# A change to a kernel

A Trainium2 kernel in raw Bass. Each change is traced through the code before it is run; then its result is given, and at the end why.

## The inputs

From the reference program:

~~~python
D_MODEL = 1024
BATCH = 1
SEQ = 1024
DEPTH = 2
DEC_BATCH = 8
DEC_SEQ = 8
PAST_LEN = 2048
PAGE_SIZE = 128
N_A_LAYERS = DEPTH // 2
N_B_LAYERS = DEPTH - N_A_LAYERS
A_HEADS = 8
A_DQK = D_MODEL // 16
A_DV = D_MODEL // A_HEADS
A_CHUNK = 64
A_F_BIAS_LO = 3.0
A_F_BIAS_HI = 6.0
B_HEADS = 8
B_D_NOPE = 128
B_D_ROPE = 64
B_D_V = 128
B_KV_RANK = D_MODEL // 4
B_Q_RANK = D_MODEL // 2
Q_BLOCK = 128
ROPE_THETA = 10000.0
ATTN_SCALE = (B_D_NOPE + B_D_ROPE) ** -0.5
N_EXPERTS = 16
N_GROUPS = 4
EXPERTS_PER_GROUP = N_EXPERTS // N_GROUPS
TOP_K = 2
D_EXPERT = D_MODEL // 2
MOE_BLOCK = 128
ALPHA = (2 * DEPTH) ** 0.25
BETA = (8 * DEPTH) ** -0.25
EPS = 1e-6
kernel_name = 'yoco_mlstm_mla_grouped_moe_decoder_step'
f32 = jnp.float32
~~~

The reference program's inputs, by name, type and shape:

~~~text
x_prompt: float32 [1, 1024, 1024]
x_sample: float32 [8, 8, 1024]
cache_latent: float32 [160, 128, 256]
cache_krope: float32 [160, 128, 64]
page_table: int32 [8, 16]
state_C: float32 [1, 8, 8, 64, 128]
state_n: float32 [1, 8, 8, 64]
state_m: float32 [1, 8, 8]
c_prompt: float32 [1, 1024]
c_sample: float32 [8, 1024]
ada_w: float32 [2, 1024, 6144]
ada_b: float32 [2, 6144]
ln_g: float32 [2, 2, 1024]
ln_b: float32 [2, 2, 1024]
a_w_in: float32 [1, 1024, 3088]
a_b_gates: float32 [1, 16]
a_norm_g: float32 [1, 1024]
a_w_out: float32 [1, 1024, 1024]
b_w_kv_a: float32 [1024, 320]
b_kv_norm_g: float32 [256]
b_w_uk: float32 [256, 8, 128]
b_w_uv: float32 [256, 8, 128]
b_w_dq: float32 [1, 1024, 512]
b_q_norm_g: float32 [1, 512]
b_w_uq: float32 [1, 512, 1536]
b_w_o: float32 [1, 1024, 1024]
router_w: float32 [1024, 16]
router_b: float32 [16]
e_w_gate: float32 [2, 16, 1024, 512]
e_w_up: float32 [2, 16, 1024, 512]
e_w_down: float32 [2, 16, 512, 1024]
~~~

## The kernel

This version passes the check below. Parts that the changes do not touch are left out, as marked.

~~~python
from contextlib import ExitStack
import math
import numpy as np
import concourse.bass as bass
from concourse import mybir
F32 = mybir.dt.float32
F32R = mybir.dt.float32r
I32 = mybir.dt.int32
ALU = mybir.AluOpType
ACT = mybir.ActivationFunctionType
AX = mybir.AxisListType.X
P = 128
D = 1024
KD = D // P
HALF = 512
# ... lines 16 to 18 left out
N = SEQ + NSAMP
PT = SEQ // P
TILES = PT + 1
H = 8
DK = 64
DV = 128
AUG = DV + 1
PAIRS = H // 2
# ... lines 27 to 43 left out
SHIFT1, SCALE1, GATE1, SHIFT2, SCALE2, GATE2 = range(6)
class Shared:
    pass
def rows_of(t):
    return NSAMP if t is TILES - 1 else P
def load_mods(eng, g, dst, layer, which, sample, sem):
    at = (layer * 6 + which) * D
    if not sample:
        eng.dma_start(dst[:, :], g.mods[0:1, at:at + D].broadcast_to([P, D])).then_inc(sem, 16)
    else:
        for b in range(BATCHES):
            src = g.mods[1 + b:2 + b, at:at + D].broadcast_to([STEPS, D])
            eng.dma_start(dst[b * STEPS:(b + 1) * STEPS, :], src).then_inc(sem, 16)
# ... lines 57 to 61 left out
        def sb(n, s, d=F32):
            return ctx.enter_context(nc.sbuf_tensor(f"in_{n}", s, d))
        def sem(n):
            return nc.alloc_semaphore(f"in_{n}")
# ... lines 66 to 74 left out
        wh, wl = sb("w_upper", [P, 2, KD, HALF], F32R), sb("w_lower", [P, 2, KD, HALF], F32R)
# ... lines 76 to 83 left out
        cT, ex, sc = sb("c", [P, KD * 9]), sb("c_exp", [P, KD * 9]), sb("c_silu", [P, KD * 9])
        aout, ab = moved[:, 0:HALF], moved[:, HALF:D]
        psT = ctx.enter_context(nc.psum_tensor("in_psT", [P, KD, P], F32))
        ps = ctx.enter_context(nc.psum_tensor("in_ps", [P, 3, HALF], F32))
        psG = ctx.enter_context(nc.psum_tensor("in_psG", [P, 2, HALF], F32))
        psA = ctx.enter_context(nc.psum_tensor("in_psA", [P, HALF], F32))
        s_gw, s_gh, s_T, s_xT, s_h, s_hh, s_hl, s_hi, s_lo, s_mm, s_ev, s_gm, s_ge, s_gt, s_gc = (sem(x) for x in (
            "gate_weights_loaded", "gate_upper", "x_turned", "xT_copied", "hT_ready", "hT_upper", "hT_lower", "w_upper",
            "w_lower", "tile_summed", "tile_out", "gates_summed", "gates_out", "gates_turned", "gates_copied"))
# ... lines 93 to 97 left out
        s_st = [sem("stored_even"), sem("stored_odd"), sem("stored_sample")]
        s_c, s_exp, s_silu = sem("c_loaded"), sem("c_exp"), sem("silu_ready")
        FIRST = 4
# ... lines 101 to 130 left out
        block = ctx.enter_context(nc.Block())
# ... lines 132 to 226 left out
        def _(po):
            po.dma_start(graw[:], g.a_w_in[:, A_IN:A_IN + GATES].rearrange("(k p) n -> p k n", p=P)).then_inc(s_gw, 16)
            for c in range(1, CHUNKS):
                with po.Fori(0, KD // 2) as i:
                    for par in range(2):
                        k = i * 2 + par
                        po.wait_ge(s_lo, KD * c + k + 1)
                        po.dma_start(raw[:, par, :], g.a_w_in[bass.ds(k * P, P), c * HALF:(c + 1) * HALF]
                                     ).then_inc(s_raw[par], 16)
        def upper(act, c, i, par):
            act.wait_ge(s_raw[par], 16 * (KD // 2) * (c - 1) + 16 * i + 16)
            nc.scalar.copy(wh[:, c % 2, bass.ds(i * 2 + par, 1), :].rearrange("p o n -> p (o n)"), raw[:, par, :]
                           ).then_inc(s_hi, 1)
        def lower(v, c, i, par):
            v.wait_ge(s_hi, KD * c + i * 2 + par + 1)
            at = (slice(None), c % 2, bass.ds(i * 2 + par, 1), slice(None))
            nc.vector.tensor_tensor(wl[at].rearrange("p o n -> p (o n)"), raw[:, par, :],
                                    wh[at].rearrange("p o n -> p (o n)").bitcast(F32), ALU.subtract).then_inc(s_lo, 1)
# ... lines 245 to 497 left out
            def turn(t):
                n = rows_of(t)
                pe.wait_ge(s_x[t if t < 2 else 2 if t < 4 else 3 if t < PT else 4], 16)
                if t:
                    pe.wait_ge(s_xT, t)
                for k in range(KD):
                    mm = T.transpose(psT[:, k, 0:n], g.x[0:n, t, k * P:(k + 1) * P], g.ident[0:n, 0:n])
                mm.then_inc(s_T, 1)
# ... lines 506 to 715 left out
def stage_mlstm(nc, g):
    ORDER = (0, PT) + tuple(range(1, PT))
    LAST = len(ORDER) - 1
    S = ORDER.index(PT)
    with nc.cleanup_on_exit(), ExitStack() as ctx:
        def sb(n, s, d=F32):
# ... lines 722 to 743 stand in the diff
        s_tc, s_E, s_Nc, s_Yc, s_byz, s_qzT, s_qzt = (sem(x) for x in (
            "qkT_ready", "exp_ready", "heads_kept", "y_kept", "by_batch", "by_batchT_ready", "by_batch_turned"))
        s_qs, s_kw, s_sel, s_sga, s_smask, s_zero = (sem(x) for x in (
            "queries_scaled", "keys_weighted", "exp_masked", "gate_scaled", "sample_masked", "gaps_zeroed"))
        s_P, s_C, s_mv, s_y, s_set = (sem(x) for x in ("weighted", "state_ready", "variance", "y_ready", "tables_set"))
        s_qk, s_mb, s_ib, s_sg = ([sem(f"{x}_loaded{z}") for z in range(2)] for x in ("qk", "M", "inter", "gate"))
# ... lines 750 to 755 stand in the diff
        def at(i):
# ... lines 757 to 772 left out
            return a.rearrange("p (a b) -> p a b", b=32)[:, :, 0:16]
# ... lines 774 to 780 stand in the diff
                t, s, sample = at(i)
                if not sample:
                    sp.dma_start(dst(slice(0, P)), src(slice(t * P, t * P + P))).then_inc(sems[s], 16)
                else:
                    for a in range(4):
                        sp.dma_start(dst(slice(32 * a, 32 * a + 16)), src(slice(t * P + 16 * a, t * P + 16 * a + 16))
# ... lines 787 to 820 left out
            sp.dma_start(Cs[:], g.state).then_inc(s_cs, 16)
            for i in range(2, LAST + 1):
                if i < LAST:
                    early(i + 1)
                late(i)
# ... lines 826 to 834 stand in the diff
        def _(pe):
            T = nc.tensor
            def turn(i):
# ... lines 838 to 886 left out
            def products(i):
# ... lines 888 to 900 left out
                def carried(h):
# ... lines 902 to 904 left out
                    else:
                        for z in range(4):
                            r = slice(32 * z, 32 * z + 16)
                            T.matmul(head_at(h, r), qzT[:, h, r], Cs[:, z, h, :], start=False, stop=True,
                                     skip_group_check=True)
# ... lines 910 to 921 left out
            def turn_y(i, a):
                t, s, _ = at(i)
                pe.wait_ge(s_y, i + 1)
                if 2 * i + a >= 1:
                    pe.wait_ge(s_Yc, 2 * i + a)
# ... lines 927 to 932 stand in the diff
                if i != S:
                    add(i)
                if i < LAST:
                    turn(i + 1)
                products(i)
                if sample_part(i) is not None:
                    add_sample(i)
                if i < LAST:
                    scores(i + 1)
                if i + 1 == S:
                    turn_by_batch()
# ... lines 944 to 952 stand in the diff
            G.memset(g.x[:, 3:7, :], 0.0)
# ... lines 954 to 987 left out
            def gate(i):
# ... lines 989 to 1007 left out
                G.tensor_tensor(r, r, w, ALU.mult)
                po.drain()
                po.wait_ge(s_sg[s], loads(i))
                if i >= 1:
# ... lines 1012 to 1017 stand in the diff
            po.wait_ge(s_mb[S % 2], turn_no(S))
            G.tensor_tensor(Mb[:, S % 2, :, 0:NSAMP], Mb[:, S % 2, :, 0:NSAMP],
                            g.lmask[:].unsqueeze(1).broadcast_to([P, H, NSAMP]), ALU.subtract).then_inc(s_smask, 1)
            keys(1)
            for i in range(LAST + 1):
                if i < LAST:
                    queries(i + 1)
                if i == 0:
# ... lines 1026 to 1034 stand in the diff
            def queries_keys(i):
                act.wait_ge(s_T, i + 1)
                if i >= 1:
                    act.wait_ge(s_qs, i)
                A.copy(qT[:], psT[:, 0, :].rearrange("p (a s) -> p a s", a=PAIRS))
# ... lines 1040 to 1042 left out
            def exponentials(i):
# ... lines 1044 to 1049 left out
                for h in range(H):
                    dst = sixteen(ex[:, s, h, :]) if sample else ex[:, s, h, :]
# ... lines 1052 to 1064 left out
            def keys_by_batch():
                act.wait_ge(s_kz, 1)
                act.wait_ge(s_kw, S + 1)
                for a in range(4):
                    r = slice(32 * a, 32 * a + 16)
                    for z in range(2):
                        A.activation(kwz[r, a, :, z, :], kw[r, S % 2, :].rearrange("p (h k) -> p h k", h=H), ACT.Copy,
                                     scale=g.zmask[r, z:z + 1])
                act.drain()
                act.sem_inc(s_kwz, 1)
            def keep(i):
                s = i % 2
                act.wait_ge(s_N, i + 1)
                if i >= 2:
# ... lines 1079 to 1085 stand in the diff
                t, s, sample = at(i)
                act.wait_ge(s_Y, 2 * i + a + 1)
                if sample:
                    A.copy(g.mixT[:, 4 * a:4 * a + 4, SEQ:N].rearrange("p k (a b) -> p k a b", b=16),
                           psY[:].rearrange("p k (a b) -> p k a b", b=32)[:, :, :, 0:16]).then_inc(s_Yc, 1)
                else:
                    A.copy(g.mixT[:, 4 * a:4 * a + 4, t * P:(t + 1) * P], psY[:]).then_inc(s_Yc, 1)
            def decay(i):
                z = sample_part(i)
                act.wait_ge(s_N, S + 1)
# ... lines 1096 to 1101 stand in the diff
            exponentials(1)
            for i in range(LAST + 1):
                if i < LAST:
                    queries_keys(i + 1)
                if i + 1 == S:
# ... lines 1107 to 1112 stand in the diff
                    for z in range(2):
                        A.copy(qzT[:, 4 * z:4 * z + 4, :], psU[:, z, :].rearrange("p (h t) -> p h t", h=4))
                    act.drain()
                    act.sem_inc(s_qzT, 1)
                if i + 2 <= LAST:
                    exponentials(i + 2)
                if i == S:
                    keys_by_batch()
# ... lines 1121 to 1129 stand in the diff
            V.tensor_scalar(kfac[:], g.factors[:, 2, :, :], DK ** -0.5, None, ALU.mult)
            V.memset(power[:], -0.5)
            V.memset(va[:, 0:2, :, DV:AUG], 1.0)
# ... lines 1133 to 1193 left out
            def leave(i):
                s = i % 2
                v.wait_ge(s_sga, i + 1)
                if i >= 2:
                    v.wait_ge(s_Y, 2 * (i - 1))
                for h in range(H):
                    V.scalar_tensor_tensor(out=y[:, s, h * DV:(h + 1) * DV], in0=num[:, s, h, 0:DV],
                                           scalar=mv[:, s, h, 0:1], in1=sga[:, h * DV:(h + 1) * DV],
# ... lines 1202 to 1220 stand in the diff
        def sem(n):
# ... lines 1222 to 1248 stand in the diff
        s_again = [sem(f"x_again{j}") for j in range(3)]
        s_sample = sem("sample_mods_loaded")
        s_st = [sem("h2_stored0"), sem("h2_stored1")]
        block = ctx.enter_context(nc.Block())
        PARTS = ((0, 1), (1, 4), (4, PT))
        @block.sync
        def _(sp):
            def again(j):
# ... lines 1257 to 1270 stand in the diff
            load_mods(sp, g, shift, layer, SHIFT2, False, s_ld)
            sp.wait_ge(s_rz, 1)
            sp.dma_start(rw[:, :, 0:E], g.router_w.rearrange("(k p) e -> p k e", p=P)).then_inc(s_rw, 16)
# ... lines 1274 to 1280 stand in the diff
                n = rows_of(t)
                sp.wait_ge(s_h2, t + 1)
                sp.dma_start(g.h2[t * P:t * P + n, :], h2[0:n, t % 2, :]).then_inc(s_st[t % 2], 16)
            sp.wait_ge(s_st[0], 16 * (PT // 2 + 1))
            sp.wait_ge(s_st[1], 16 * (PT // 2))
        @block.tensor
        def _(pe):
            T = nc.tensor
# ... lines 1289 to 1295 stand in the diff
                    if t == 0:
                        pe.wait_ge(s_lo, k + 1)
# ... lines 1298 to 1306 stand in the diff
                n = rows_of(t)
                pe.wait_ge(s_h2, t + 1)
                if t >= 1:
                    pe.wait_ge(s_hT, t)
                for k in range(KD):
                    mm = T.transpose(psT[:, k, 0:n], h2[0:n, t % 2, k * P:(k + 1) * P], g.ident[0:n, 0:n])
                mm.then_inc(s_T, 1)
            def logits(t):
# ... lines 1315 to 1324 left out
            def fold_logits(t):
                n = rows_of(t)
                pe.wait_ge(s_Rc, t + 1)
                if t >= 1:
                    pe.wait_ge(s_done, t)
# ... lines 1330 to 1356 stand in the diff
                act.wait_ge(s_var, t + 1)
                S.activation(sd[0:n, :], sd[0:n, :], ACT.Sqrt).then_inc(s_sd, 1)
            def copy_turned(t):
                n = rows_of(t)
                act.wait_ge(s_T, t + 1)
# ... lines 1362 to 1364 left out
            def logits_out(t):
                n = rows_of(t)
                act.wait_ge(s_L, t + 1)
                S.copy(g.logits[0:n, t, :], psL[0:n, 0:E]).then_inc(s_done, 1)
            def parts_out(t):
# ... lines 1370 to 1392 stand in the diff
            logits_out(LAST - 2)
            parts_out(LAST - 1)
            copy_turned(LAST)
            logits_out(LAST - 1)
            parts_out(LAST)
            logits_out(LAST)
        @block.vector
        def _(v):
# ... lines 1401 to 1411 left out
            def lower(t):
                n, par = rows_of(t), t % 2
                v.wait_ge(s_mh, t + 1)
                V.tensor_tensor(ml[:, par, :, 0:n], g.mixT[:, :, t * P:t * P + n], mh[:, par, :, 0:n].bitcast(F32),
# ... lines 1416 to 1427 stand in the diff
                v.drain()
# ... lines 1429 to 1445 left out
            def h2_of(t, source, factor, add, plus):
                n, o = rows_of(t), h2[0:rows_of(t), t % 2, :]
                if t >= 2:
                    v.wait_ge(s_st[t % 2], 16 * (t // 2))
                    v.wait_ge(s_T, t - 1)
# ... lines 1451 to 1466 stand in the diff
                    v.wait_ge(s_ld, 64)
                finish_x(t)
                h2_of(t, g.x[:, t, :], scale, shift, 1.0)
# ... lines 1470 to 1482 left out
def stage_experts(nc, g, layer):
    with nc.cleanup_on_exit(), ExitStack() as ctx:
        def sb(n, s, d=F32):
            return ctx.enter_context(nc.sbuf_tensor(f"e{layer}_{n}", s, d))
        def sem(n):
            return nc.alloc_semaphore(f"e{layer}_{n}")
        UNIT = KD * FE
        PIECES = 4
        PC = UNIT // PIECES
        raw = sb("raw", [P, 3, UNIT])
        wh = sb("wh", [P, 3, UNIT], F32R)
        routing_at = nc.sbuf_base + UNIT * 4
        wl = sb("wl", [P, 3, UNIT], F32R)
# ... lines 1496 to 1502 left out
        psG = ctx.enter_context(nc.psum_tensor(f"e{layer}_psG", [P, 2, FE], F32))
# ... lines 1504 to 1506 left out
        s_hi = [sem(f"upper_parts{z}") for z in range(3)]
        s_lo = [sem(f"lower_parts{z}") for z in range(3)]
# ... lines 1509 to 1511 left out
        s_silu, s_hid, s_ht, s_hh, s_hl, s_out, s_st, s_fill, s_end = (sem(n) for n in (
            "silu_ready", "hidden_ready", "hidden_turned", "hT_upper", "hT_lower", "y_out", "y_stored", "unused_filled", "passed"))
        s_ld, s_e, s_oh, s_cnt, s_hot, s_num, s_tab = (sem(x) for x in (
            "side_loaded", "exp_ready", "choices", "counted", "places_ready", "tokens_summed", "tables_ready"))
        block = ctx.enter_context(nc.Block())
# ... lines 1517 to 1681 left out
            def upper(z, b, pieces=range(PIECES)):
                act.wait_ge(s_raw[z], b * 16 + 16)
                for c in pieces:
                    S.copy(wh[:, z, c * PC:(c + 1) * PC], raw[:, z, c * PC:(c + 1) * PC]).then_inc(s_hi[z], 1)
# ... lines 1686 to 1759 left out
            def lower(z, b, pieces=range(PIECES)):
                for c in pieces:
                    v.wait_ge(s_hi[z], b * PIECES + PIECES + c + 1)
                    at = slice(c * PC, (c + 1) * PC)
                    V.tensor_tensor(wl[:, z, at], raw[:, z, at], wh[:, z, at].bitcast(F32), ALU.subtract
                                    ).then_inc(s_lo[z], 1)
# ... lines 1766 to 1956 left out
def stage_combine(nc, g, layer, last):
    with nc.cleanup_on_exit(), ExitStack() as ctx:
        def sb(n, s, d=F32):
            return ctx.enter_context(nc.sbuf_tensor(f"c{layer}_{n}", s, d))
        def sem(n):
            return nc.alloc_semaphore(f"c{layer}_{n}")
# ... lines 1963 to 1966 left out
        lg, lbS, gate = sb("lg", [P, D]), sb("lb_sample", [NSAMP, D]), sb("gate", [P, 2, D])
        lb33, both_rows, ones = sb("lb33", [33, D]), sb("lb_rows", [33, D], F32R), sb("ones33", [33, P], F32R)
        ya, yb = sb("ya", [P, RING, D]), sb("yb", [P, RING, D])
        psN = ctx.enter_context(nc.psum_tensor(f"c{layer}_psN", [P, 2, D], F32))
        s_zero, s_lb, s_lg, s_lbS, s_gate, s_gateS, s_row, s_low = (sem(x) for x in (
            "rows_zeroed", "lb_loaded", "lg_loaded", "lb_sample_loaded", "gate_loaded", "gate_sample_loaded",
            "lb_upper", "lb_lower"))
        s_first, s_both, s_mean, s_ss, s_dev, s_cen, s_rec, s_diag, s_mm, s_x, s_st = (sem(x) for x in (
            "first_weighted", "both_summed", "mean_ready", "squares_summed", "deviation", "centred", "reciprocal",
            "diagonal_ready", "scaled", "x_ready", "y_stored"))
        s_g = [sem(f"rows_gathered{r}") for r in range(RING)]
        block = ctx.enter_context(nc.Block())
# ... lines 1979 to 2129 left out
    LAST = TILES - 1
    with nc.cleanup_on_exit(), ExitStack() as ctx:
        def sb(n, s, d=F32):
            return ctx.enter_context(nc.sbuf_tensor(f"l_{n}", s, d))
        def sem(n):
            return nc.alloc_semaphore(f"l_{n}")
# ... lines 2136 to 2147 left out
        lg, lb, gate = sb("lg", [P, D]), sb("lb", [P, D]), sb("gate", [P, D])
        x_sample = gate[0:NSAMP, :]
        scale, shift = sb("scale", [P, D]), sb("shift", [P, D])
# ... lines 2151 to 2156 left out
        rows, feat, gain = sb("rows", [4 * KD, P]), sb("features", [P, 4, KD]), sb("gain", [P, KD])
# ... lines 2158 to 2161 left out
        psT = ctx.enter_context(nc.psum_tensor("l_psT", [P, KD, P], F32))
# ... lines 2163 to 2170 left out
        s_gate, s_gateS, s_ln, s_mods, s_side, s_wdq = (sem(x) for x in (
            "gate_loaded", "gate_sample_loaded", "norm_loaded", "mods_loaded", "side_loaded", "wdq_loaded"))
        s_first, s_gated, s_mid, s_var, s_dev, s_off, s_zn, s_h = (sem(x) for x in (
            "first_weighted", "gated", "y_used", "variance", "deviation", "offset_ready", "normalised_x",
            "h_ready"))
        s_g = [sem("rows_gathered0"), sem("rows_gathered1")]
        s_T, s_xh, s_xl, s_mm, s_ss, s_ms, s_root, s_nrm, s_post, s_out, s_cql, s_hT, s_hTc = (sem(x) for x in (
            "turned", "x_upper", "x_lower", "projected", "squares_summed", "mean_squares", "roots", "normalised",
            "latents_turned", "latents_out", "cq_lower", "h_turned", "h_copied"))
        s_st = [sem("rows_stored0"), sem("rows_stored1")]
        s_kept = [sem("x_kept0"), sem("x_kept1")]
        block = ctx.enter_context(nc.Block())
# ... lines 2183 to 2251 left out
            def turn(i, z):
                t, n = i, rows_of(i)
                pe.wait_ge(s_zn, i + 1)
                if i >= 1:
                    pe.wait_ge(s_xl, 2 * (i - 1) + z + 1)
                for k in range(4 * z, 4 * z + 4):
                    mm = T.transpose(psT[:, k, 0:n], g.x[0:n, t, k * P:(k + 1) * P], g.ident[0:n, 0:n])
                mm.then_inc(s_T, 1)
# ... lines 2260 to 2326 left out
            def upper(k):
                act.wait_ge(s_vec, 1)
                act.wait_ge(s_raw[k], 32)
                S.activation(whk[:, k, :], raw[:, k, 0:KVA], ACT.Copy, scale=feat[:, 0, k:k + 1])
                S.activation(whq[:, k, :], raw[:, k, KVA:], ACT.Copy, scale=gain[:, k:k + 1])
                act.drain()
                act.sem_inc(s_up, 1)
# ... lines 2334 to 2434 left out
            def lower(k):
                v.wait_ge(s_up, k + 1)
                V.scalar_tensor_tensor(out=wlk[:, k, :], in0=raw[:, k, 0:KVA], scalar=feat[:, 0, k:k + 1],
                                       in1=whk[:, k, :].bitcast(F32), op0=ALU.mult, op1=ALU.subtract)
                V.scalar_tensor_tensor(out=wlq[:, k, :], in0=raw[:, k, KVA:], scalar=gain[:, k:k + 1],
                                       in1=whq[:, k, :].bitcast(F32), op0=ALU.mult, op1=ALU.subtract)
                v.drain()
                v.sem_inc(s_low, 1)
# ... lines 2443 to 2572 left out
        def sb(n, s, d=F32):
            return ctx.enter_context(nc.sbuf_tensor(f"a_{n}", s, d))
        def sem(n):
            return nc.alloc_semaphore(f"a_{n}")
# ... lines 2577 to 2585 left out
        qn, kT = sb("qn", [P, SEQ]), sb("kT", [P, SEQ])
# ... lines 2587 to 2606 left out
        s_c, s_w, s_wh, s_wl, s_job, s_ja, s_jv, s_swap, s_qr, s_S, s_max, s_exp, s_nrm, s_T, s_pT, s_o, s_oa, s_ov = (
            sem(x) for x in (
                "trig_loaded", "weights_loaded", "wq_upper", "wq_lower", "job_summed", "jobs_out_act", "jobs_out_dve",
                "halves_swapped", "q_rope_ready", "scores", "maxima", "exp_ready", "weights_ready", "weights_turned",
                "pT_ready", "outputs_summed", "outputs_out", "outputs_added"))
# ... lines 2612 to 2616 left out
        s_ln = sem("norm_loaded")
# ... lines 2618 to 2622 left out
        block = ctx.enter_context(nc.Block())
# ... lines 2624 to 2851 left out
                def turn(t, i, c):
                    pe.wait_ge(s_nrm, h * TILE_COUNT + t + 1)
                    pe.wait_ge(s_pT, h * TILE_COUNT + t + 1)
                    for j in range(4 if i is None else i + 1):
                        mm = T.transpose(psP[:, j, :], pb[:, t % 2, j * P:(j + 1) * P], g.ident[:])
                    if c == 3:
                        mm = T.transpose(psP[0:STEPS, 4, :], pb[:, t % 2, HALF:HALF + STEPS], g.ident[:])
                    mm.then_inc(s_T, 1)
# ... lines 2860 to 3066 left out
            def lower(pair, par2):
                v.wait_ge(s_wh, pair * 2 + par2 + 1)
                V.tensor_tensor(wnl[:], wn[:], wnh[:].bitcast(F32), ALU.subtract).then_inc(s_wl, 1)
                if not par2:
                    v.wait_ge(s_wrh, pair + 1)
                    V.tensor_tensor(wrl[:], wr[:], wrh[:].bitcast(F32), ALU.subtract).then_inc(s_wrl, 1)
# ... lines 3073 to 3277 left out
def build(nc, ins, const, outs, stages=99):
    g = Shared()
    g.x_prompt = ins["x_prompt"]
    g.x_sample = ins["x_sample"]
# ... lines 3282 to 3288 left out
    g.a_norm_g = ins["a_norm_g"]
    g.a_w_out = ins["a_w_out"]
# ... lines 3291 to 3318 left out
    ctx = ExitStack()
    with ctx:
        def dram(n, s, d=F32):
            return nc.dram_tensor(n, s, d, kind="Internal").ap()
        def sb(n, s, d=F32):
            return ctx.enter_context(nc.sbuf_tensor(n, s, d))
# ... lines 3325 to 3348 left out
        g.logits = sb("logits", [P, TILES, E])
        g.weight = sb("weight", [P, 2, TILES])
# ... lines 3351 to 3354 left out
        with ExitStack() as gated:
            def gsb(n, s):
                return gated.enter_context(nc.sbuf_tensor(n, s, F32))
# ... lines 3358 to 3360 left out
            g.decay = gsb("decay", [P, PAIRS, PT])
# ... lines 3362 to 3372 stand in the diff
            stage_combine(nc, g, 0, True)
        g.mix_at = -(-nc.sbuf_base // 32) * 32
        with nc.sbuf_tensor("mixT1", [P, KD, N], F32) as g.mixT:
            with ExitStack() as attending:
                def asb(n, s):
                    return attending.enter_context(nc.sbuf_tensor(n, s, F32))
# ... lines 3379 to 3382 left out
                g.s_first = [attending.enter_context(nc.semaphore(f"first_weights{h}")) for h in range(H)]
# ... lines 3384 to 3396 left out
def kernel(**inputs):
# ... lines 3398 to 3416 left out
    Cs, ns = cs[None, ..., :DV], cs[None, ..., DV]
# ... lines 3418 to 3422 left out
~~~

## The check

Each version is built for the chip and then run in the instruction-level simulator with its race detector on. The run must end, and the outputs must be finite and agree with the reference within bounds. A version can fail by a data race, a semaphore race, a deadlock, NaN or inf, wrong values, a read of memory that it has not written, or a refusal by the build. The simulator fills memory that was never written with NaN and refuses most reads of bytes that still belong to an earlier tile.

## Change 1, to the kernel above

~~~diff
--- before.py
+++ after.py
@@ -722,22 +722,36 @@
             return ctx.enter_context(nc.sbuf_tensor(f"m_{n}", s, d))
         def sem(n):
             return nc.alloc_semaphore(f"m_{n}")
-        qk, va, sig = sb("qk", [P, 2, D]), sb("va", [P, 3, H, AUG]), sb("sig", [P, 2, D])
-        Mb, iB = sb("Mb", [P, 2, H, P]), sb("iB", [P, 2, PAIRS, P])
-        ex = sb("ex", [P, 2, H, P])
-        qT, kT, qsT = sb("qT", [P, PAIRS, P]), sb("kT", [P, PAIRS, P]), sb("qsT", [P, 2, PAIRS, P])
-        kw = sb("kw", [P, 2, H * DK])
+        va, sig = sb("va", [P, 3, H, AUG]), sb("sig", [P, 2, D])
         kfac = sb("kfac", [P, TILES, H])
-        C, Cs = sb("C", [P, 2, PAIRS, AUG]), sb("Cs", [P, 4, H, AUG])
+        C = sb("C", [P, 2, PAIRS, AUG])
         num, sga, y = sb("num", [P, 2, H, AUG]), sb("sga", [P, D]), sb("y", [P, 2, D])
         st, mv = sb("st", [P, H, 6]), sb("mv", [P, 2, H, 2])
         dn, inv = sb("dn", [P, H]), sb("inv", [P, 2, H])
         vr, rt, nw, power = sb("vr", [P, H]), sb("rt", [P, H]), sb("nw", [P, H]), sb("power", [P, H])
+        ng = sb("norm", [P, KD])
+        weights_at = [g.early_at + 2 * (KD - 1 - k) * D * 4 for k in range(KD)]
+        others_end = nc.sbuf_base
+        kw, qsT = sb("kw", [P, 2, H * DK]), sb("qsT", [P, 2, PAIRS, P])
+        ex = sb("ex", [P, 2, H, P])
+        ex_end = nc.sbuf_base
+        kT, qT = sb("kT", [P, PAIRS, P]), sb("qT", [P, PAIRS, P])
+        turned_end = nc.sbuf_base
+        iB, qk = sb("iB", [P, 2, PAIRS, P]), sb("qk", [P, 2, D])
+        qk_end = nc.sbuf_base
+        Mb = sb("Mb", [P, 2, H, P])
+        Mb_end = nc.sbuf_base
+        Cs = sb("Cs", [P, 4, H, AUG])
+        assert others_end <= weights_at[7] and ex_end <= weights_at[5]
+        assert turned_end <= weights_at[4] and qk_end <= weights_at[3] and Mb_end <= weights_at[2]
+        assert nc.sbuf_base <= weights_at[0]
+        land = [g.x[:, r, :] for r in (1, 7, 8, 2, 3, 4, 5, 6)]
+        wh, wl = ([g.o_w[:, KD - 1 - k, z, :] for k in range(KD)] for z in range(2))
         qz = g.x[:, 0, :].rearrange("p (h z k) -> p h z k", h=H, z=2)
         kwz = g.x[:, 3:7, :].rearrange("p a (h z k) -> p a h z k", h=H, z=2)
         qzT = g.x[:, 2, :].rearrange("p (h t) -> p h t", h=H)
-        psT = ctx.enter_context(nc.psum_tensor("m_psT", [P, 2, HALF], F32))
-        psN = ctx.enter_context(nc.psum_tensor("m_psN", [P, 3, HALF], F32))
+        psT, psN = (g.o_ps[:, a, :].rearrange("p (z n) -> p z n", z=2) for a in range(2))
+        psN2 = ctx.enter_context(nc.psum_tensor("m_psN2", [P, HALF], F32))
         psU = ctx.enter_context(nc.psum_tensor("m_psU", [P, 2, HALF], F32))
         psY = ctx.enter_context(nc.psum_tensor("m_psY", [P, 4, P], F32))
         s_T, s_S, s_N, s_U, s_Y = (sem(x) for x in ("turned", "scores", "heads_summed", "state_added", "y_turned"))
@@ -750,6 +764,9 @@
         s_va = [sem(f"values_loaded{z}") for z in range(3)]
         s_cs, s_st, s_dec = sem("state_loaded"), sem("states_stored"), sem("state_decayed")
         s_kz, s_kwz = sem("batch_keys_zeroed"), sem("keys_by_batch")
+        s_w = [sem(f"out_w_loaded{k}") for k in range(KD)]
+        s_ng, s_side, s_hi, s_lo, s_mh, s_ml, s_out = (sem(x) for x in (
+            "out_norm_loaded", "out_side_loaded", "out_w_upper", "out_w_lower", "mix_upper", "mix_lower", "tile_projected"))
         block = ctx.enter_context(nc.Block())
         def half(h):
             return slice(DK * (h % 2), DK * (h % 2) + DK)
@@ -774,7 +791,7 @@
         def head_at(h, rows=slice(0, P)):
             if h < 6:
                 return psN[rows, h % 2, (h // 2) * AUG:(h // 2 + 1) * AUG]
-            return psN[rows, 2, (h - 6) * AUG:(h - 5) * AUG]
+            return psN2[rows, (h - 6) * AUG:(h - 5) * AUG]
         @block.sync
         def _(sp):
             def rows(i, dst, src, sems):
@@ -826,9 +843,17 @@
                 if i == S + 6:
                     sp.wait_ge(s_C, parts_added(S + 4))
                     sp.dma_start(g.C_s, Cs[:]).then_inc(s_st, 16)
+                    sp.dma_start(ng[:], g.a_norm_g).then_inc(s_ng, 16)
+                    for k in range(3):
+                        sp.dma_start(land[k], g.a_w_out[k * P:(k + 1) * P, :]).then_inc(s_w[k], 16)
+            for k in range(3, KD):
+                sp.dma_start(land[k], g.a_w_out[k * P:(k + 1) * P, :]).then_inc(s_w[k], 16)
+            load_mods(sp, g, g.o_gate, 0, GATE1, False, s_side)
+            sp.dma_start(g.x[:, 0, :], g.x_prompt[0:P, :]).then_inc(s_side, 16)
             sp.wait_ge(s_C, parts_added(LAST))
             sp.dma_start(g.C_p, C[:, PT % 2, :, :]).then_inc(s_st, 16)
             sp.wait_ge(s_st, 32)
+            sp.wait_ge(s_side, 32)
         def loads(i):
             return turn_no(i) + (48 if i >= S and i % 2 == S % 2 else 0)
         @block.tensor
@@ -927,6 +952,26 @@
                 for k in range(4):
                     mm = T.transpose(psY[:, k, :], y[:, s, (4 * a + k) * P:(4 * a + k + 1) * P], g.ident[:])
                 mm.then_inc(s_Y, 1)
+            def project(t, ks):
+                if ks[0] == 0:
+                    pe.wait_ge(s_ml, t + 1)
+                    if t == 0:
+                        pe.wait_ge(s_P, LAST + 1)
+                    else:
+                        pe.wait_ge(s_Nc, LAST + 1)
+                for k in ks:
+                    if t == 0:
+                        pe.wait_ge(s_lo, k + 1)
+                    for c in range(2):
+                        dst = psT[:, c, :] if t == 0 else psN[:, c, :]
+                        cols = slice(c * HALF, (c + 1) * HALF)
+                        T.matmul(dst, g.o_mh[:, t, k, :], wh[k][:, cols], start=(k == 0), stop=False,
+                                 skip_group_check=True)
+                        T.matmul(dst, g.o_mh[:, t, k, :], wl[k][:, cols], start=False, stop=False, skip_group_check=True)
+                        mm = T.matmul(dst, g.o_ml[:, t, k, :], wh[k][:, cols], start=False, stop=(k == KD - 1),
+                                      skip_group_check=True)
+                if ks[-1] == KD - 1:
+                    mm.then_inc(s_out, 1)
             turn(0)
             scores(0)
             for i in range(LAST + 1):
@@ -944,9 +989,13 @@
                 if i >= 2:
                     turn_y(i - 2, 0)
                     turn_y(i - 2, 1)
-            for i in (LAST - 1, LAST):
-                for a in range(2):
-                    turn_y(i, a)
+            project(0, range(KD))
+            for a in range(2):
+                turn_y(LAST - 1, a)
+            project(1, range(KD // 2))
+            for a in range(2):
+                turn_y(LAST, a)
+            project(1, range(KD // 2, KD))
         @block.gpsimd
         def _(po):
             G = nc.gpsimd
@@ -1012,6 +1061,10 @@
                     po.wait_ge(s_y, i)
                 G.tensor_tensor(by_head(sga[:]), by_head(sig[:, s, :]), r.unsqueeze(2).broadcast_to([P, H, DV]),
                                 ALU.mult).then_inc(s_sga, 1)
+            def lower_mix(t):
+                po.wait_ge(s_mh, t + 1)
+                G.tensor_tensor(g.o_ml[:, t % 2, :, :], g.mixT[:, :, t * P:(t + 1) * P],
+                                g.o_mh[:, t % 2, :, :].bitcast(F32), ALU.subtract).then_inc(s_ml, 1)
             keys(0)
             queries(0)
             causal(0)
@@ -1026,9 +1079,13 @@
                     causal(1)
                 if i + 2 <= LAST:
                     causal(i + 2)
+                if i == LAST - 1:
+                    lower_mix(0)
+                    lower_mix(1)
                 gate(i)
                 if i + 2 <= LAST:
                     keys(i + 2)
+            lower_mix(2)
         @block.scalar
         def _(act):
             A = nc.scalar
@@ -1079,7 +1136,7 @@
                     act.wait_ge(s_y, i - 1)
                 for b in range(2):
                     A.copy(num[:, s, b:6:2, :], psN[:, b, 0:3 * AUG].rearrange("p (h v) -> p h v", h=3))
-                A.copy(num[:, s, 6:8, :], psN[:, 2, 0:2 * AUG].rearrange("p (h v) -> p h v", h=2))
+                A.copy(num[:, s, 6:8, :], psN2[:, 0:2 * AUG].rearrange("p (h v) -> p h v", h=2))
                 act.drain()
                 act.sem_inc(s_Nc, 1)
             def keep_y(i, a):
@@ -1096,6 +1153,11 @@
                 for h in range(H):
                     c = A.activation(Cs[:, z, h, :], Cs[:, z, h, :], ACT.Copy, scale=g.decayS[:, z, h:h + 1])
                 c.then_inc(s_dec, 1)
+            def upper_w(k):
+                act.wait_ge(s_w[k], 16)
+                A.activation(wh[k], land[k], ACT.Copy, scale=ng[:, k:k + 1]).then_inc(s_hi, 1)
+            def upper_mix(t):
+                A.copy(g.o_mh[:, t % 2, :, :], g.mixT[:, :, t * P:(t + 1) * P]).then_inc(s_mh, 1)
             queries_keys(0)
             exponentials(0)
             act.wait_ge(s_zero, 1)
@@ -1107,6 +1169,21 @@
                     by_batch()
                 if sample_part(i) is not None:
                     decay(i)
+                if i == LAST - 1:
+                    upper_mix(0)
+                    upper_mix(1)
+                    act.wait_ge(s_ng, 16)
+                    upper_w(0)
+                if i == LAST:
+                    act.wait_ge(s_st, 16)
+                    upper_w(1)
+                    upper_w(2)
+                    upper_w(3)
+                    act.wait_ge(s_kw, LAST + 1)
+                    act.wait_ge(s_qs, LAST + 1)
+                    upper_w(4)
+                    act.wait_ge(s_S, LAST + 1)
+                    upper_w(5)
                 keep(i)
                 if i + 1 == S:
                     act.wait_ge(s_qzt, 1)
@@ -1121,9 +1198,14 @@
                 if i >= 2:
                     keep_y(i - 2, 0)
                     keep_y(i - 2, 1)
-            for i in (LAST - 1, LAST):
-                for a in range(2):
-                    keep_y(i, a)
+            upper_w(6)
+            upper_w(7)
+            for a in range(2):
+                keep_y(LAST - 1, a)
+            act.wait_ge(s_out, 1)
+            upper_mix(2)
+            for a in range(2):
+                keep_y(LAST, a)
         @block.vector
         def _(v):
             V = nc.vector
@@ -1202,19 +1284,32 @@
                                            op0=ALU.subtract, op1=ALU.mult)
                 v.drain()
                 v.sem_inc(s_y, 1)
+            def lower_w(k):
+                v.wait_ge(s_hi, k + 1)
+                V.scalar_tensor_tensor(out=wl[k], in0=land[k], scalar=ng[:, k:k + 1], in1=wh[k].bitcast(F32),
+                                       op0=ALU.mult, op1=ALU.subtract).then_inc(s_lo, 1)
             weigh(0)
             for i in range(LAST + 1):
                 if i != S:
                     states(i)
                 if sample_part(i) is not None:
                     sample_states(i)
+                if i == LAST - 1:
+                    lower_w(0)
+                    lower_w(1)
+                if i == LAST:
+                    for k in range(2, 6):
+                        lower_w(k)
                 if i < LAST:
                     weigh(i + 1)
                 variances(i)
+                if i == LAST:
+                    lower_w(6)
+                    lower_w(7)
                 if i >= 1:
                     leave(i - 1)
             leave(LAST)
-def stage_out_proj(nc, g, layer, weight, x_prompt, x_sample, norm=None):
+def stage_out_proj(nc, g, layer, weight, x_prompt, x_sample):
     with nc.cleanup_on_exit(), ExitStack() as ctx:
         def sb(n, s, d=F32):
             return ctx.enter_context(nc.sbuf_tensor(f"o{layer}_{n}", s, d))
@@ -1222,27 +1317,34 @@
             return nc.alloc_semaphore(f"o{layer}_{n}")
         LAST = TILES - 1
         raw = sb("w_raw", [P, 2, D])
-        wh, wl = sb("w_upper", [P, KD, D], F32R), sb("w_lower", [P, KD, D], F32R)
         rw = sb("rw", [P, KD, 32])
-        mh, ml = sb("mix_upper", [P, 2, KD, P], F32R), sb("mix_lower", [P, 2, KD, P], F32R)
         z, stats, mv, sd = sb("z", [P, D]), sb("stats", [P, 2, 6]), sb("mv", [P, 2]), sb("sd", [P, 1])
         lg, lb = sb("lg", [P, D]), sb("lb", [P, D])
-        ng = sb("norm", [P, KD])
-        gate, scale, shift = sb("gate", [P, D]), sb("scale", [P, D]), sb("shift", [P, D])
+        scale, shift = sb("scale", [P, D]), sb("shift", [P, D])
         h2 = sb("h2", [P, 2, D])
         hT = sb("hT", [P, KD, P])
         shiftS = sb("shift_sample", [P, D])
         land = [raw[:, 0, :], raw[:, 1, :], h2[:, 0, :], h2[:, 1, :], hT[:].rearrange("p k t -> p (k t)"), z[:, :],
                 raw[:, 0, :], raw[:, 1, :]]
         gateS, scaleS = raw[:, 0, :], raw[:, 1, :]
-        ps = ctx.enter_context(nc.psum_tensor(f"o{layer}_ps", [P, 2, D], F32))
+        ps = g.o_ps if layer == 0 else ctx.enter_context(nc.psum_tensor("o1_ps", [P, 2, D], F32))
         psT = ctx.enter_context(nc.psum_tensor(f"o{layer}_psT", [P, KD, P], F32))
         psR = ctx.enter_context(nc.psum_tensor(f"o{layer}_psR", [P, HALF], F32))
         psL = ctx.enter_context(nc.psum_tensor(f"o{layer}_psL", [P, HALF], F32))
         parts, fold = sb("logit_parts", [P, P]), sb("fold", [P, E])
+        if layer == 0:
+            assert nc.sbuf_base <= g.early_at
+            halves, gate, mh, ml = g.o_w, g.o_gate, g.o_mh, g.o_ml
+            EARLY = 2
+        else:
+            halves, gate = sb("w_halves", [P, KD, 2, D], F32R), sb("gate", [P, D])
+            mh, ml = sb("mix_upper", [P, 2, KD, P], F32R), sb("mix_lower", [P, 2, KD, P], F32R)
+            EARLY = 0
+        wh, wl = ([halves[:, KD - 1 - k, z, :] for k in range(KD)] for z in range(2))
+        SPLIT = EARLY + 1 if EARLY else 0
         s_rz, s_fold, s_Rc, s_L = (sem(x) for x in ("router_zeroed", "fold_ready", "parts_out", "logits_folded"))
-        s_hi, s_lo, s_ld, s_gate, s_rw, s_ng, s_mh, s_ml, s_Y, s_read, s_var, s_sd, s_h2, s_T, s_hT, s_R, s_done = (
-            sem(x) for x in ("w_upper", "w_lower", "side_loaded", "gate_loaded", "router_loaded", "norm_loaded", "mix_upper",
+        s_hi, s_lo, s_ld, s_gate, s_rw, s_mh, s_ml, s_Y, s_read, s_var, s_sd, s_h2, s_T, s_hT, s_R, s_done = (
+            sem(x) for x in ("w_upper", "w_lower", "side_loaded", "gate_loaded", "router_loaded", "mix_upper",
                              "mix_lower", "y_summed", "y_read", "variance", "deviation", "h2_ready", "h2_turned", "h2T_ready",
                              "logits_summed", "logits_out"))
         s_w = [sem(f"w_loaded{k}") for k in range(KD)]
@@ -1257,14 +1359,13 @@
                 lo, hi = PARTS[j]
                 sp.dma_start(g.x[:, lo:hi, :], x_prompt[lo * P:hi * P, :].rearrange("(t p) d -> p t d", p=P)
                              ).then_inc(s_again[j], 16)
-            if norm is not None:
-                sp.dma_start(ng[:], norm).then_inc(s_ng, 16)
-            for k in range(KD):
-                if k >= 6:
-                    sp.wait_ge(s_lo, k - 5)
-                sp.dma_start(land[k], weight[k * P:(k + 1) * P, :]).then_inc(s_w[k], 16)
-            load_mods(sp, g, gate, layer, GATE1, False, s_gate)
-            again(0)
+            if not EARLY:
+                for k in range(KD):
+                    if k >= 6:
+                        sp.wait_ge(s_lo, k - 5)
+                    sp.dma_start(land[k], weight[k * P:(k + 1) * P, :]).then_inc(s_w[k], 16)
+                load_mods(sp, g, gate, layer, GATE1, False, s_gate)
+                again(0)
             sp.dma_start(lg[:], g.ln_g[2 * layer:2 * layer + 1, :].broadcast_to([P, D])).then_inc(s_ld, 16)
             sp.dma_start(lb[:], g.ln_b[2 * layer:2 * layer + 1, :].broadcast_to([P, D])).then_inc(s_ld, 16)
             load_mods(sp, g, scale, layer, SCALE2, False, s_ld)
@@ -1274,7 +1375,8 @@
             again(1)
             again(2)
             sp.dma_start(g.x[0:NSAMP, PT, :], x_sample).then_inc(s_again[2], 16)
-            sp.wait_ge(s_lo, KD)
+            if not EARLY:
+                sp.wait_ge(s_lo, KD)
             for which, dst in ((GATE1, gateS), (SCALE2, scaleS), (SHIFT2, shiftS)):
                 load_mods(sp, g, dst, layer, which, True, s_sample)
             for t in range(TILES):
@@ -1289,7 +1391,8 @@
             def project(t, ks):
                 n, par = rows_of(t), t % 2
                 if ks[0] == 0:
-                    pe.wait_ge(s_ml, t + 1)
+                    if t >= SPLIT:
+                        pe.wait_ge(s_ml, t + 1 - SPLIT)
                     if t >= 2:
                         pe.wait_ge(s_read, t - 1)
                 for k in ks:
@@ -1298,9 +1401,9 @@
                     up, lw = mh[:, par, k, 0:n], ml[:, par, k, 0:n]
                     for c in range(2):
                         dst, cols = ps[0:n, par, c * HALF:(c + 1) * HALF], slice(c * HALF, (c + 1) * HALF)
-                        T.matmul(dst, up, wh[:, k, cols], start=(k == 0), stop=False)
-                        T.matmul(dst, up, wl[:, k, cols], start=False, stop=False)
-                        mm = T.matmul(dst, lw, wh[:, k, cols], start=False, stop=(k == KD - 1))
+                        T.matmul(dst, up, wh[k][:, cols], start=(k == 0), stop=False)
+                        T.matmul(dst, up, wl[k][:, cols], start=False, stop=False)
+                        mm = T.matmul(dst, lw, wh[k][:, cols], start=False, stop=(k == KD - 1))
                 if ks[-1] == KD - 1:
                     mm.then_inc(s_Y, 1)
             def turn(t):
@@ -1330,27 +1433,34 @@
                 else:
                     pe.wait_ge(s_fold, 1)
                 T.matmul(psL[0:n, 0:E], parts[:, 0:n], fold[:], start=True, stop=True).then_inc(s_L, 1)
-            project(0, range(KD))
-            project(1, range(KD))
-            for t in range(TILES - 2):
-                project(t + 2, range(KD // 2))
+            FIRST = 3 if EARLY else 2
+            for t in range(EARLY, FIRST):
+                project(t, range(KD))
+            for t in range(TILES):
+                if t + FIRST < TILES:
+                    project(t + FIRST, range(KD // 2))
                 turn(t)
                 if t >= 1:
                     fold_logits(t - 1)
-                project(t + 2, range(KD // 2, KD))
-                logits(t)
-            for t in (LAST - 1, LAST):
-                turn(t)
-                fold_logits(t - 1)
+                if t + FIRST < TILES:
+                    project(t + FIRST, range(KD // 2, KD))
                 logits(t)
             fold_logits(LAST)
+        if EARLY:
+            @block.gpsimd
+            def _(po):
+                for t in range(SPLIT, TILES):
+                    n, par = rows_of(t), t % 2
+                    po.wait_ge(s_mh, t + 1 - SPLIT)
+                    nc.gpsimd.tensor_tensor(ml[:, par, :, 0:n], g.mixT[:, :, t * P:t * P + n],
+                                            mh[:, par, :, 0:n].bitcast(F32), ALU.subtract).then_inc(s_ml, 1)
         @block.scalar
         def _(act):
             S = nc.scalar
             def upper(t):
                 n, par = rows_of(t), t % 2
-                if t >= 2:
-                    act.wait_ge(s_Y, t - 1)
+                if t - 2 >= EARLY:
+                    act.wait_ge(s_Y, t - 1 - EARLY)
                 S.copy(mh[:, par, :, 0:n], g.mixT[:, :, t * P:t * P + n]).then_inc(s_mh, 1)
             def deviation(t):
                 n = rows_of(t)
@@ -1370,23 +1480,23 @@
                 n = rows_of(t)
                 act.wait_ge(s_R, t + 1)
                 S.copy(parts[:, 0:n], psR[:, 0:n]).then_inc(s_Rc, 1)
-            upper(0)
-            if norm is not None:
-                act.wait_ge(s_ng, 16)
-            for k in range(KD):
-                act.wait_ge(s_w[k], 16)
-                if norm is not None:
-                    S.activation(wh[:, k, :], land[k], ACT.Copy, scale=ng[:, k:k + 1]).then_inc(s_hi, 1)
-                else:
-                    S.copy(wh[:, k, :], land[k]).then_inc(s_hi, 1)
-            upper(1)
+            if EARLY:
+                upper(3)
+            else:
+                upper(0)
+                for k in range(KD):
+                    act.wait_ge(s_w[k], 16)
+                    S.copy(wh[k], land[k]).then_inc(s_hi, 1)
+                upper(1)
             for t in range(TILES):
                 if t >= 3:
                     logits_out(t - 3)
                 if t >= 2:
                     parts_out(t - 2)
-                if t + 2 < TILES:
+                if t + 2 < TILES and not EARLY:
                     upper(t + 2)
+                if t + 4 < TILES and EARLY:
+                    upper(t + 4)
                 deviation(t)
                 if t >= 1:
                     copy_turned(t - 1)
@@ -1416,12 +1526,14 @@
                                 ALU.subtract).then_inc(s_ml, 1)
             def normalise(t):
                 n, par = rows_of(t), t % 2
-                v.wait_ge(s_Y, t + 1)
+                if t >= EARLY:
+                    v.wait_ge(s_Y, t + 1 - EARLY)
                 V.tensor_tensor(z[0:n, :], ps[0:n, par, :], (gate if t < PT else gateS)[0:n, :], ALU.mult
                                 ).then_inc(s_read, 1)
-                if t + 2 < TILES:
+                if t + 2 < TILES and not EARLY:
                     lower(t + 2)
-                v.wait_ge(s_again[0 if t == 0 else 1 if t < 4 else 2], 32 if t >= 4 else 16)
+                if t > 0 or not EARLY:
+                    v.wait_ge(s_again[0 if t == 0 else 1 if t < 4 else 2], 32 if t >= 4 else 16)
                 v.drain()
                 V.scalar_tensor_tensor(out=z[0:n, :], in0=g.x[0:n, t, :], scalar=ALPHA, in1=z[0:n, :],
                                        op0=ALU.mult, op1=ALU.add)
@@ -1451,16 +1563,13 @@
                 V.scalar_tensor_tensor(out=o, in0=factor[0:n, :], scalar=plus, in1=source, op0=ALU.add, op1=ALU.mult)
                 v.drain()
                 V.tensor_tensor(o, o, add[0:n, :], ALU.add).then_inc(s_h2, 1)
-            lower(0)
-            for k in range(KD):
-                v.wait_ge(s_hi, k + 1)
-                if norm is not None:
-                    V.scalar_tensor_tensor(out=wl[:, k, :], in0=land[k], scalar=ng[:, k:k + 1],
-                                           in1=wh[:, k, :].bitcast(F32), op0=ALU.mult, op1=ALU.subtract).then_inc(s_lo, 1)
-                else:
-                    V.tensor_tensor(wl[:, k, :], land[k], wh[:, k, :].bitcast(F32), ALU.subtract).then_inc(s_lo, 1)
-            lower(1)
-            v.wait_ge(s_gate, 16)
+            if not EARLY:
+                lower(0)
+                for k in range(KD):
+                    v.wait_ge(s_hi, k + 1)
+                    V.tensor_tensor(wl[k], land[k], wh[k].bitcast(F32), ALU.subtract).then_inc(s_lo, 1)
+                lower(1)
+                v.wait_ge(s_gate, 16)
             for t in range(PT):
                 normalise(t)
                 if t == 0:
@@ -3362,11 +3471,18 @@
             g.decayS = gsb("decay_sample", [P, 4, H])
             if stages >= 2:
                 stage_front(nc, g)
-            with nc.sbuf_tensor("mixT0", [P, KD, N], F32) as g.mixT:
+            early_at = nc.sbuf_usable_end // 32 * 32 - (2 * KD + 5) * D * 4
+            g.early_at = early_at
+            g.o_w = nc.alloc_sbuf_tensor_at("o0_w_halves", [P, KD, 2, D], F32R, offset=early_at)
+            early_at += 2 * KD * D * 4
+            g.o_gate = nc.alloc_sbuf_tensor_at("o0_gate", [P, D], F32, offset=early_at)
+            g.o_mh = nc.alloc_sbuf_tensor_at("o0_mix_upper", [P, 2, KD, P], F32R, offset=early_at + D * 4)
+            g.o_ml = nc.alloc_sbuf_tensor_at("o0_mix_lower", [P, 2, KD, P], F32R, offset=early_at + 3 * D * 4)
+            with nc.sbuf_tensor("mixT0", [P, KD, N], F32) as g.mixT, nc.psum_tensor("o0_ps", [P, 2, D], F32) as g.o_ps:
                 if stages >= 4:
                     stage_mlstm(nc, g)
                 if stages >= 5:
-                    stage_out_proj(nc, g, 0, g.a_w_out, g.x_prompt, g.x_sample, g.a_norm_g)
+                    stage_out_proj(nc, g, 0, g.a_w_out, g.x_prompt, g.x_sample)
         if stages >= 7:
             stage_experts(nc, g, 0)
         if stages == 8:
~~~

### Trace

1. The hunks, in order.
- mLSTM buffers are reordered; `weights_at[k]` and asserts bound their overlap with `g.o_w`; `land`, `wh`, `wl`, `ng` are new; `psT`, `psN` become halves of `g.o_ps`; `psN2` is new.
- New semaphores `s_w`, `s_ng`, `s_side`, `s_hi`, `s_lo`, `s_mh`, `s_ml`, `s_out`.
- `head_at` and `keep` use `psN2`.
- SP loads `ng`, `land[0..7]`, `g.o_gate`, `g.x[:, 0, :]`.
- PE gains `project(0)`, `project(1)`; Pool `lower_mix`; ACT `upper_w`, `upper_mix`; DVE `lower_w`.
- `stage_out_proj` gains `EARLY = 2`, `SPLIT = 3`, `FIRST = 3`, shifted waits and a Pool block.
- `build` fixes addresses for `o_w`, `o_gate`, `o_mh`, `o_ml` and allocates `o0_ps`.

2. Constants. PT = 8, TILES = 9, ORDER = (0, 8, 1, ..., 7), S = 1; LAST = 8 in both stages. PSUM in the mLSTM: `o_ps` 4 banks, `psN2` 1, `psU` 2, `psY` 1, total 8. Out-projection: 4 + 2 + 1 + 1 = 8. The SBUF total behind the asserts depends on omitted allocations and cannot be formed.

3. Landing rows. `land` = x rows 1, 7, 8, 2, 3, 4, 5, 6. `qz` is row 0, `qzT` row 2, `kwz` rows 3 to 6. At i = 7, `sp.wait_ge(s_C, parts_added(S + 4))` precedes `land[0..2]` (rows 1, 7, 8, no printed user). `land[3..7]` and row 0 are issued after the loop, behind the same wait. The readers of `kwz` are in `add_sample`, whose body is left out, as is `parts_added`. The name and the `Cs` store behind it mark the last sample part. `qzT` is read in `products(1)`, which PE issues before any `add_sample`.

4. Aliasing of `o_w`. Slot k covers `weights_at[k]` plus 8 KiB, with k = 0 highest.
- k = 0 lies above all buffers by the last assert.
- k = 1 starts at or above `weights_at[2]` ≥ `Mb_end`, so it meets only `Cs`. `act.wait_ge(s_st, 16)` precedes `upper_w(1)`. `s_st` has two DMAs; can the `C_p` store fill the count? It waits for `parts_added(LAST)`, raised by `states(8)` on DVE, which follows `lower_w(1)` at i = 7, which waits `s_hi` ≥ 2, which follows the wait itself. At that wait only the `Cs` store has been issued.
- k = 2 meets `Cs` and not `Mb`, since `Mb_end <= weights_at[2]`.
- k = 3 can meet `Mb`, last read by `exponentials(8)` on ACT at i = 6, with `keep(6)` and `keep(7)` draining ACT in between. Pool's smask write sits far earlier.
- k = 4 can meet `iB`, `qk`: `s_kw` ≥ 9 and `s_qs` ≥ 9 precede it, and `queries_keys(8)` at i = 7 waited `s_T` ≥ 9 for `turn(8)`.
- k = 5 can meet `kT`, `qT`: `act.wait_ge(s_S, LAST + 1)` covers `scores(8)`.
- k = 6, 7 can meet `kw`, `qsT`, `ex`: they follow `keep(8)`, which waited `s_N` ≥ 9; PE issues `add(8)` before `products(8)`, and the Trainium skill, "PSUM — Partial Sum Buffer", states that matmuls start and complete in program order.
Each `wl[k]` write waits `s_hi` ≥ k+1 and inherits these orders.

5. Is there a cycle among the new waits? DVE at i = 7: `states(7)`, then `lower_w(1)` needs ACT at i = 8, so `keep(7)` must pass, needing `products(7)`. That needs `weigh(7)` (i = 6) and `states` up to 6, all earlier on DVE. `upper_w(5)` waits for `scores(8)`, which PE issues at i = 7 after `products(7)`, before `weigh(8)` is needed. `upper_w(3)` needs `land[3]`, issued after `late(8)`; its waits are left out. `lower_w(6)` waits on ACT after `keep_y(6, *)`, needing `turn_y(6)`, needing `s_y` ≥ 7 from `leave(6)` at i = 7, already behind DVE. `project(0)` waits `s_lo` up to 8, reached before `leave(7)`; `turn_y(7)` then waits `s_y` ≥ 8. ACT's `keep_y(7, *)` precedes `act.wait_ge(s_out, 1)`, and PE raised `s_out` before `turn_y(7)`. Every chain ends at an earlier instruction.

6. `upper_mix(0)`, `upper_mix(1)` at i = 7 read `mixT` tiles 0 and 1. Tile 0 is ORDER[0], tile 1 is ORDER[2]; `keep_y(2, *)` runs at i = 4 on ACT, with drains in `keep(5)`, `keep(6)`. `upper_mix(2)` reads tile 2 = ORDER[3], written at i = 5. It overwrites `o_mh` slot 0, read by `project(0)` (`s_out` ≥ 1) and `lower_mix(0)`, which `project(0)` waited for through `s_ml` ≥ 1. `lower_mix(2)` waits `s_mh` ≥ 3 before overwriting `o_ml` slot 0, so it also follows `project(0)`. Pool at i = 7 waits `s_mh` ≥ 2, which ACT raises after `queries_keys(8)`; Pool's `queries(8)` needs the same point or earlier.

7. PSUM reuse. `project(0)` writes both `psT` banks. Readers: ACT's `queries_keys(8)`, ordered through `s_lo` ← `s_hi` after ACT drains, and the score reader, covered by `pe.wait_ge(s_P, LAST + 1)`. `project(1)` writes `psN` after `s_Nc` ≥ 9 from `keep(8)`. The interleaved `turn_y` writes `psY`, another bank, so the open group in `psN` keeps its written-bits; each bank gets one `start=True` at k = 0. `psN[:, c, :]` equals `ps[:, 1, c*HALF:...]` as read later. The matmul operands remain float32r tensors; Pool's `lower_mix` touches SBUF only, and whether Pool may write float32r the Trainium skill does not say.

8. Out-projection counts with EARLY. `upper(t)` runs t = 3..8, giving `s_mh` = t−2; Pool waits `t + 1 - SPLIT` = t−2; `project(t)` waits `s_ml` ≥ t−2. `s_Y` counts projections 2..8: project(t) gives t−1. `normalise(t)` waits t−1. `upper(4)` waits `s_Y` ≥ 1, project(2), the last reader of slot 0; `upper(8)` waits 5, project(6). `upper(3)` overwrites slot 1, read by `project(1)` in the previous block; that order, like the reads of `o_ps`, `o_gate` and row 0, rests on the block boundary, with SP ending on `s_side` ≥ 32 (16 + 16).

9. PE order: project(2), then per t project(t+3), turn(t). project(t+3) waits `s_read` ≥ t+2, i.e. the first op of `normalise(t+1)`, which needs project(t+1) and DVE past `h2_of(t)`; `h2_of(t)` waits `s_T` ≥ t−1, turn(t−2), earlier on PE. ACT's `upper(t+4)` waits project(t+2), needing normalise(t) begun and `deviation(t−1)`, earlier on ACT. For t = 8 the sample tile order on DVE is left out. With layer 1, EARLY = 0, FIRST = 2 reproduces the old sequence. The removed `s_lo` wait guarded `raw` as a landing buffer, unused when EARLY; `again(1)` overwrites rows 1 to 3 in a new block.

10. Weighing. No printed line yields a race, cycle or miscount. The riskiest new access is `upper_w(1)` writing over `Cs` while the store reads it, closed by `act.wait_ge(s_st, 16)` with the second store unable to issue earlier. Residual risk lies in the space asserts, the float32r Pool output and omitted waits for `iB` and `kwz`. The version should pass.

Verdict before the run: it passes the check (chance of passing: 66 in 100).

### Result

The version passed the check.

## Why change 1 passed

A near version read memory that it had not written, or went out of bounds:

~~~text
RuntimeError: Attempt to read data for psum tensor o0_ps (id: 9) accessed memory that's potentially conflicting with
  - m_psT (line 753, 
~~~

From that version to this one:

~~~diff
--- before.py
+++ after.py
@@ -751,6 +751,6 @@
         kwz = g.x[:, 3:7, :].rearrange("p a (h z k) -> p a h z k", h=H, z=2)
         qzT = g.x[:, 2, :].rearrange("p (h t) -> p h t", h=H)
-        psT = ctx.enter_context(nc.psum_tensor("m_psT", [P, 2, HALF], F32))
-        psN = ctx.enter_context(nc.psum_tensor("m_psN", [P, 3, HALF], F32))
+        psT, psN = (g.o_ps[:, a, :].rearrange("p (z n) -> p z n", z=2) for a in range(2))
+        psN2 = ctx.enter_context(nc.psum_tensor("m_psN2", [P, HALF], F32))
         psU = ctx.enter_context(nc.psum_tensor("m_psU", [P, 2, HALF], F32))
         psY = ctx.enter_context(nc.psum_tensor("m_psY", [P, 4, P], F32))
@@ -792,5 +792,5 @@
             if h < 6:
                 return psN[rows, h % 2, (h // 2) * AUG:(h // 2 + 1) * AUG]
-            return psN[rows, 2, (h - 6) * AUG:(h - 5) * AUG]
+            return psN2[rows, (h - 6) * AUG:(h - 5) * AUG]
         @block.sync
         def _(sp):
@@ -1137,5 +1137,5 @@
                 for b in range(2):
                     A.copy(num[:, s, b:6:2, :], psN[:, b, 0:3 * AUG].rearrange("p (h v) -> p h v", h=3))
-                A.copy(num[:, s, 6:8, :], psN[:, 2, 0:2 * AUG].rearrange("p (h v) -> p h v", h=2))
+                A.copy(num[:, s, 6:8, :], psN2[:, 0:2 * AUG].rearrange("p (h v) -> p h v", h=2))
                 act.drain()
                 act.sem_inc(s_Nc, 1)
@@ -1328,5 +1328,5 @@
                 raw[:, 0, :], raw[:, 1, :]]
         gateS, scaleS = raw[:, 0, :], raw[:, 1, :]
-        ps = ctx.enter_context(nc.psum_tensor(f"o{layer}_ps", [P, 2, D], F32))
+        ps = g.o_ps if layer == 0 else ctx.enter_context(nc.psum_tensor("o1_ps", [P, 2, D], F32))
         psT = ctx.enter_context(nc.psum_tensor(f"o{layer}_psT", [P, KD, P], F32))
         psR = ctx.enter_context(nc.psum_tensor(f"o{layer}_psR", [P, HALF], F32))
@@ -3479,5 +3479,5 @@
             g.o_mh = nc.alloc_sbuf_tensor_at("o0_mix_upper", [P, 2, KD, P], F32R, offset=early_at + D * 4)
             g.o_ml = nc.alloc_sbuf_tensor_at("o0_mix_lower", [P, 2, KD, P], F32R, offset=early_at + 3 * D * 4)
-            with nc.sbuf_tensor("mixT0", [P, KD, N], F32) as g.mixT:
+            with nc.sbuf_tensor("mixT0", [P, KD, N], F32) as g.mixT, nc.psum_tensor("o0_ps", [P, 2, D], F32) as g.o_ps:
                 if stages >= 4:
                     stage_mlstm(nc, g)
~~~

The change makes `project(0)` and `project(1)` write their results to PSUM in `stage_mlstm`, while `normalise(0)` and `normalise(1)` read them in `stage_out_proj` with no projection of their own (`if t >= EARLY` skips the `s_Y` wait). The data must cross a stage boundary under one tensor.

Three lines keep this right. `nc.psum_tensor("o0_ps", [P, 2, D], F32) as g.o_ps` is opened in `build` around both stages. `psT, psN = (g.o_ps[:, a, :]...` makes the mLSTM's destinations views of it. `ps = g.o_ps if layer == 0` makes the reader use the same tensor. Since `o_ps` gives `psN` only two banks, heads 6 and 7 move to `psN2`; the total stays 4 + 1 + 2 + 1 = 8 banks.

The near version kept `m_psT` and `m_psN` local to the mLSTM and allocated a fresh `o0_ps` in the next stage. The first read of it, likely `ps[0:n, par, :]` in `normalise(0)`, met bytes last written as `m_psT`, which is what the message names. The rule is the check's: most reads of bytes that still belong to an earlier tile are refused. There `m_psT` spans two banks and `m_psN` three, so matching addresses might have given right data on a chip; not run. The simulator pass settles nothing about the chip.

The trace in hindsight. Step 7 decided it: "`psN[:, c, :]` equals `ps[:, 1, c*HALF:...]` as read later", resting on step 1's note that `psT`, `psN` are halves of `g.o_ps`. One detail of step 4 is false: for k = 3 it puts both `keep(6)` and `keep(7)` between `exponentials(8)` and `upper_w(3)`, but at i = 6 ACT issues `keep(6)` before `exponentials(8)`, so of these two only the drain in `keep(7)` lies between them. That drain is enough, and the conclusion stands. In step 7, no printed drain lies between `queries_keys(8)` and `upper_w(0)`, so "after ACT drains" rests on left-out lines for the first matmul of `project(0)`.

Step 10 named `upper_w(1)` over `Cs` as the riskiest access; the near run points instead to the PSUM hand-over, which the trace closed in one line without flagging it. Step 3 rested on left-out lines (`parts_added`, `add_sample`), step 5 on `late(8)`, step 4 on the omitted readers of `iB`, step 8 on the block boundary, step 9 on the sample order. The pass settles the space asserts, the build's acceptance of Pool's float32r output and the absence of a reported race, in the simulator only.

To carry over. When work is hoisted into an earlier stage and its result is read in a later one, check that writer and reader use views of one tensor allocated around both stages; most reads of that result through a fresh allocation over the same banks are refused as another tile's bytes.
